# A change to a kernel

A Trainium2 kernel in Tile. Each change is traced through the code before it is run; then its result is given, and at the end why.

## The inputs

From the reference program:

~~~python
D_MODEL = 1024
BATCH = 1
SEQ = 512
DEPTH = 2
DEC_BATCH = 8
DEC_SEQ = 4
PAST_LEN = 2048
PAGE_SIZE = 128
HEAD_DIM = 64
SB_HEADS = 4
SB_WIDTH = SB_HEADS * HEAD_DIM
FOX_HEADS = 4
FOX_WIDTH = FOX_HEADS * HEAD_DIM
SSM_HEADS = 8
SSM_HEAD_DIM = 64
SSM_INNER = SSM_HEADS * SSM_HEAD_DIM
SSM_GROUPS = 2
SSM_STATE = 128
SSM_CONV = 4
SSM_CONV_DIM = SSM_INNER + 2 * SSM_GROUPS * SSM_STATE
SSM_CHUNK = 128
Q_BLOCK = 128
N_BRANCH = 3
FFN_HIDDEN = 4 * D_MODEL
RMS_EPS = 1e-6
NEG_INF = -1e30
DT_MIN = 0.001
DT_MAX = 0.1
SPLIT_SIZES = (SB_WIDTH, SB_WIDTH, SB_WIDTH, FOX_WIDTH, FOX_WIDTH, FOX_WIDTH, FOX_HEADS,
               SSM_INNER, SSM_CONV_DIM, SSM_HEADS, N_BRANCH * D_MODEL)
IN_WIDTH = sum(SPLIT_SIZES)
kernel_name = 'hybrid_stickbreak_ssd_fox_step'
~~~

The reference program's inputs, by name, type and shape:

~~~text
x_prompt: float32 [1, 512, 1024]
x_sample: float32 [8, 4, 1024]
cache_sb_k: float32 [2, 160, 128, 4, 64]
cache_sb_v: float32 [2, 160, 128, 4, 64]
cache_fox_k: float32 [2, 160, 128, 4, 64]
cache_fox_v: float32 [2, 160, 128, 4, 64]
cache_fox_logf: float32 [2, 160, 128, 4]
state_ssm: float32 [2, 8, 8, 64, 128]
state_conv: float32 [2, 8, 3, 1024]
page_table: int32 [8, 16]
norm1_g: float32 [2, 1024]
w_in: float32 [2, 1024, 6156]
b_forget: float32 [2, 4]
conv_w: float32 [2, 4, 1024]
conv_b: float32 [2, 1024]
dt_bias: float32 [2, 8]
a_log: float32 [2, 8]
d_skip: float32 [2, 8]
ssm_norm_g: float32 [2, 512]
w_sb_out: float32 [2, 256, 1024]
w_ssm_out: float32 [2, 512, 1024]
w_fox_out: float32 [2, 256, 1024]
w_o: float32 [2, 1024, 1024]
norm2_g: float32 [2, 1024]
w_up: float32 [2, 1024, 4096]
w_down: float32 [2, 4096, 1024]
final_norm_g: float32 [1024]
~~~

## The kernel

This version passes the check below. Parts that the changes do not touch are left out, as marked.

~~~python
from contextlib import ExitStack
import numpy as np
import concourse.bass as bass
import concourse.tile as tile
from concourse import mybir
F32 = mybir.dt.float32
F32R = mybir.dt.float32r
I32 = mybir.dt.int32
AF = mybir.ActivationFunctionType
OP = mybir.AluOpType
AX = mybir.AxisListType
PSUM = bass.MemoryType.PSUM
DRAM = bass.MemoryType.DRAM
P = 128
D = 1024
KD = D // P
DEPTH = 2
NP = 512
NB = 8
NQ = 4
NS = NB * NQ
T = NP + NS
TH = T // 2
PAST = 2048
PAGE = 128
NPG = PAST // PAGE
HD = 64
HALF = 4 * T
NEG = -1e30
EPS = 1e-6
COL_SB = 0
COL_FX = 768
COL_F = 1536
COL_Z = 1540
COL_XBC = 2052
COL_DT = 3076
COL_GATE = 3084
SLAB_SB, SLAB_FX, SLAB_SMALL, SLAB_Z, SLAB_XBC, SLAB_GATE = 0, 6, 12, 13, 17, 25
LR = NP + 3 + 7 * NB
LA = LR - 3
FFN = 4096
def _constants():
    cols, parts, at = {}, [], 0
    def add(name, a):
        nonlocal at
        b = np.zeros((P, a.shape[1]), np.float32)
        b[:a.shape[0]] = a
        cols[name] = (at, at + a.shape[1])
        parts.append(b)
        at += a.shape[1]
# ... lines 51 to 54 left out
    same = b[:, None] == b[None, :]
# ... lines 56 to 60 left out
    own = rb[:, None] == tb[None, :]
    sb = own & (tq[None, :] < q[:, None])
    fx = own & (tq[None, :] <= q[:, None])
    add("sb01", sb)
    add("sbneg", np.where(sb, 0.0, NEG))
    add("fxneg", np.where(fx, 0.0, NEG))
    add("pick", own & (tq[None, :] == q[:, None]))
    add("qsel", (r[:, None] // 32) == np.arange(4)[None, :])
# ... lines 69 to 71 left out
    sm = (tb[:, None] == tb[None, :]) & (t[:, None] <= t[None, :])
    four = lambda m: np.tile(m, (4, 1))
# ... lines 74 to 83 left out
    add("rep", np.tile(np.eye(P).reshape(P, 4, 1, 32), (1, 1, 4, 1)).reshape(P, 512))
    add("ltri", same & (pg[:, None] < pg[None, :]))
    add("selh", np.arange(4)[:, None] == h[None, :])
    return np.ascontiguousarray(np.concatenate(parts, 1)), cols
def _slabs(w, kb, n):
    depth, rows, columns = w.shape
    w = w.reshape(depth, rows // (kb * P), kb, P, columns // n, n)
    return np.ascontiguousarray(w.transpose(0, 1, 4, 3, 2, 5).reshape(depth, -1, P, kb * n))
PCOL, _at = {}, 0
for _name, _n in (("norm1_g", 8), ("norm2_g", 8), ("conv_w", 32), ("conv_b", 8), ("ssm_norm_g", 4), ("final_norm_g", 8)):
# ... lines 94 to 96 left out
NPC = _at
def _params(inputs):
    g = {n: np.asarray(inputs[n]) for n in ("norm1_g", "norm2_g", "conv_w", "conv_b", "ssm_norm_g", "final_norm_g")}
    pc = np.concatenate([g[n].reshape(-1, P) for n in g]).T
    skip = np.asarray(inputs["d_skip"]).reshape(DEPTH, 4, 2)[:, :, np.arange(P) // 64].transpose(2, 0, 1)
    fb = np.zeros((P, DEPTH, 2), np.float32)
    fb[0:4, :, 0] = np.asarray(inputs["b_forget"]).T
    fb[32:40, :, 0] = np.asarray(inputs["dt_bias"]).T
    fb[32:40, :, 1] = np.asarray(inputs["a_log"]).T
    return np.ascontiguousarray(np.concatenate([pc, skip.reshape(P, -1), fb.reshape(P, -1)], 1))
def _layout(inputs):
    w = np.asarray(inputs["w_in"])
    cols = np.concatenate([np.arange(COL_SB, COL_F), np.arange(COL_F, COL_F + 32), np.arange(COL_DT, COL_DT + 96),
                           np.arange(COL_Z, COL_XBC), np.arange(COL_XBC, COL_DT), np.arange(COL_GATE, w.shape[2])])
    out = {"w_in": _slabs(w[:, :, cols], KD, P)}
    for name, kb, n in (("w_o", KD, P), ("w_up", KD, P), ("w_down", 4, 2 * P), ("w_ssm_out", 4, 2 * P),
                        ("w_sb_out", 2, 4 * P), ("w_fox_out", 2, 4 * P)):
        out[name] = _slabs(np.asarray(inputs[name]), kb, n)
    x = np.concatenate([np.asarray(inputs["x_prompt"]).reshape(NP, D), np.asarray(inputs["x_sample"]).reshape(NS, D)])
    out["x"] = np.ascontiguousarray(x.reshape(2, TH, 2, 4, P).transpose(0, 2, 4, 3, 1))
    h0 = np.asarray(inputs["state_ssm"])
    out["state_ssm"] = np.ascontiguousarray(h0.reshape(DEPTH, 4, 2, 512, P).transpose(0, 1, 4, 2, 3))
    c0 = np.asarray(inputs["state_conv"])
    out["state_conv"] = np.ascontiguousarray(c0.reshape(DEPTH, 24, 8, P).transpose(0, 3, 2, 1))
    out["params"] = _params(inputs)
    for name in ("cache_sb_k", "cache_fox_k"):
        k = np.asarray(inputs[name])
        k = k.reshape(*k.shape[:4], 2, 32)
        out[name] = np.ascontiguousarray(k.transpose(0, 1, 5, 3, 4, 2).reshape(-1, 1024))
    pt = np.asarray(inputs["page_table"])
    p = np.arange(P) // 32
    keys = pt.reshape(2, 4, NPG)[:, p].transpose(1, 2, 0).reshape(P, 2 * NPG)
    values = pt.reshape(NB, 4, 4)[:, :, p].transpose(2, 1, 0).reshape(P, 4 * NB)
    out["page_table"] = np.ascontiguousarray(np.concatenate([keys, values, pt.reshape(P, 1)], 1))
    return out
def _restore(o):
    r = {n: o[n] for n in o if n[:2] in ("p_", "s_")}
    y = o["y"].transpose(0, 4, 1, 3, 2).reshape(T, D)
    r["y_prompt"], r["y_sample"] = y[:NP].reshape(1, NP, D), y[NP:].reshape(NB, NQ, D)
    for n in ("sb_k", "fox_k"):
        k = o[n].transpose(0, 3, 2, 1).reshape(DEPTH, T, 4, HD)
        r["p_" + n], r["s_" + n] = k[:, None, :NP], k[:, NP:].reshape(DEPTH, NB, NQ, 4, HD)
    r["p_ssm"] = o["p_state"].transpose(0, 2, 1).reshape(DEPTH, 1, 8, HD, P)
    r["s_ssm"] = o["s_state"].transpose(0, 1, 3, 4, 2).reshape(DEPTH, NB, 8, HD, P)
    c = o["conv"].transpose(0, 3, 2, 1).reshape(DEPTH, 27, D)
    r["p_conv"], r["s_conv"] = c[:, None, :3], c[:, 3:].reshape(DEPTH, NB, 3, D)
    return tuple(np.ascontiguousarray(r[n]) for n in _RETURNED)
def _trunk(ctx, tc, i, o, cc):
    nc = tc.nc
    act, dve, pool = nc.scalar, nc.vector, nc.gpsimd
    NPOOL = i["cache_sb_v"].shape[1]
    cst = ctx.enter_context(tc.tile_pool(name="cst", bufs=1))
    wp = ctx.enter_context(tc.tile_pool(name="wp", bufs=2))
    hp = ctx.enter_context(tc.tile_pool(name="hp", bufs=11))
    kvp = ctx.enter_context(tc.tile_pool(name="kvp", bufs=9))
    tr = ctx.enter_context(tc.tile_pool(name="tr", bufs=4))
    sm = ctx.enter_context(tc.tile_pool(name="sm", bufs=2))
    ps = ctx.enter_context(tc.tile_pool(name="ps", bufs=1, space=PSUM))
    dr = ctx.enter_context(tc.tile_pool(name="dr", bufs=2, space=DRAM))
    def half(dtype=F32):
        return hp.tile([P, HALF], dtype, tag="half", name="half")
    def blocks(t, n=4):
        return t[:, :n * T].rearrange("p (k t) -> p k t", t=T)
    class Feat:
        def __init__(self, n=KD, dtype=F32, now=True):
            self.n = n
            self.tiles = [blocks(half(dtype)) for _ in range(n // 4 if now else 0)]
        def at(self, k, t0, t1):
            return self.tiles[k // 4][:, k % 4, t0:t1]
    class View:
        def __init__(self, ap):
            self.ap, self.n = ap, ap.shape[1]
        def at(self, k, t0, t1):
            return self.ap[:, k, t0:t1]
    def kv(dtype=F32):
        return kvp.tile([P, 1024], dtype, tag="kv", name="kv")
    def trt():
        return tr.tile([P, 512], F32, tag="tr", name="tr")
    def tst():
        return tr.tile([P, 512], F32, tag="ts", name="ts", bufs=4)
    def gt():
        return tr.tile([P, TH], F32, tag="gt", name="gt", bufs=4)
    def rawt():
        return tr.tile([P, LR], F32, tag="raw", name="raw", bufs=5)
    BANKS = {"g": 2, "z": 2, "t": 1, "o": 1, "s": 1, "a": 1}
    def bank(tag):
        return ps.tile([P, 512], F32, tag=tag, name=tag, bufs=BANKS[tag])
    pe = {"t": 0.0}
    def mm(out, w, x, **kw):
        n = float(np.prod(x.shape[1:]))
        pe["t"] += n * (1 if x.dtype == F32R else 4) * out.shape[0] / P / 2400
        nc.tensor.matmul(out, w, x, **kw)
    def turned(out, x, one):
        pe["t"] += 0.1
        nc.tensor.transpose(out, x, one)
    def weave(*streams):
        live = [dict(g=g, n=n, a=a, b=b, done=0, at=0.0, cond=None) for g, n, a, b in streams]
        while live:
            held = [e for e in live if e["cond"] is None or e["cond"]()]
            ready = [e for e in held if e["at"] <= pe["t"]]
            if not ready:
                pe["t"] = min(e["at"] for e in held)
                continue
            s_ = min(ready, key=lambda e: e["a"] + (e["b"] - e["a"]) * e["done"] / e["n"])
            s_["done"] += 1
            try:
                r = next(s_["g"])
                s_["cond"] = r if callable(r) else None
                s_["at"] = 0.0 if callable(r) else pe["t"] + 0.3 * (r or 0.0)
            except StopIteration:
                live.remove(s_)
    def after(res, key):
        yield lambda: key in res
    def run(g):
        for _ in g:
            pass
    def some(g, n):
        for _ in range(n):
            yield next(g)
    def chain(*gs):
        for g in gs:
            yield from g
    act.preload_act_table_set("natural_log_exp_and_others")
    C = cst.tile([P, cc["reset"][0]], F32, name="C")
# ... lines 221 to 224 left out
    PC = cst.tile([P, NPC + 6 * DEPTH], F32, name="PC")
# ... lines 226 to 228 left out
    nc.gpsimd.dma_start(C[:, :P], i["consts"][:, :P])
    def cv(name, rows=P):
        a, b = cc[name]
        return C[:rows, a:b]
    ident, ones = cv("ident"), cv("ones")
    epsb = cst.tile([P, 1], F32, name="epsb")
    dve.memset(epsb, EPS)
    DSK = PC[:, NPC:NPC + 4 * DEPTH].rearrange("p (l k) -> p l k", l=DEPTH)
    FB = PC[:64, NPC + 4 * DEPTH:].rearrange("p (l n) -> p l n", l=DEPTH)
    sgnb = cst.tile([64, DEPTH], F32, name="sgnb")
    mulc = cst.tile([64, DEPTH], F32, name="mulc")
    idx = [cst.tile([P, 65], I32, name=f"idx{l}") for l in range(DEPTH)]
    def pc(name, l, k):
        c = PCOL[name, l] + k
        return PC[:, c:c + 1]
    def parameters():
        nc.sync.dma_start(C[:, 2 * P:], i["consts"][:, 2 * P:cc["reset"][0]])
        ptl = tr.tile([P, 65], I32, tag="ts", name="ptl", bufs=4)
        setup = trt()
        nc.gpsimd.dma_start(ptl, i["page_table"])
        pages = setup[:, 16:16 + 65]
        dve.tensor_copy(pages, ptl)
        for l in range(DEPTH):
            f = setup[:, 96 + 65 * l:96 + 65 * (l + 1)]
            dve.tensor_scalar(f[:, :64], pages[:, :64], float(l * NPOOL), 32.0, op0=OP.add, op1=OP.mult)
            dve.tensor_scalar(f[:, :64], f[:, :64], cv("rowbase"), None, op0=OP.add)
            dve.tensor_scalar(f[:, 64:], pages[:, 64:], float(l * NPOOL), None, op0=OP.add)
            dve.tensor_copy(idx[l], f)
        for l in range(DEPTH):
            dve.tensor_tensor(sgnb[:, l:l + 1], FB[:, l, 0:1], cv("fsgn", 64), op=OP.mult)
            act.activation(mulc[:, l:l + 1], FB[:, l, 1:2], AF.Exp)
            dve.tensor_scalar(mulc[:, l:l + 1], mulc[:, l:l + 1], -1.0, None, op0=OP.mult)
    krows = {c: i[c] for c in ("cache_sb_k", "cache_fox_k")}
    vrows = {c: i[c].rearrange("l n (s q) h d -> (l n s) (q h d)", q=4) for c in ("cache_sb_v", "cache_fox_v")}
    lrows = i["cache_fox_logf"].rearrange("l n s h -> (l n) (s h)")
    def gather(dst, rows, index):
        nc.gpsimd.indirect_dma_start(dst, None, rows, bass.IndirectOffsetOnAxis(ap=index, axis=0))
    def halves():
        return ((0, 0, TH), (1, TH, T))
    def split(hi, lo, src):
        act.copy(hi, src)
        dve.tensor_tensor(lo, src, hi.bitcast(F32), op=OP.subtract)
    def wsplit(raw, kb, n, keep=False):
        if keep:
            hi, lo = [kv(F32R).rearrange("p (k c) -> p k c", k=kb) for _ in range(2)]
        else:
            hi = wp.tile([P, kb, n], F32R, tag="wh", name="wh")
            lo = wp.tile([P, kb, n], F32R, tag="wl", name="wl")
        act.copy(hi, raw)
        dve.tensor_tensor(lo, raw, hi.bitcast(F32), op=OP.subtract)
        return hi, lo
    def wslab(src, kb, n, keep=False):
        raw = wp.tile([P, kb, n], F32, tag="wr", name="wr", bufs=2)
        nc.sync.dma_start(raw, src.rearrange("p (k c) -> p k c", k=kb))
        return wsplit(raw, kb, n, keep)
    turn = {"n": 0, "tags": ("g",)}
    def unit(w, c0, x, s):
        hi, lo = w
        kb = hi.shape[1]
        t0, t1 = s * TH, (s + 1) * TH
        turn["n"] += 1
        acc = bank(turn["tags"][turn["n"] % len(turn["tags"])])[:, :TH]
        for k in range(kb):
            wh = hi[:, k, c0:c0 + P]
            mm(acc, wh, x[0].at(k, t0, t1), start=k == 0, stop=False)
            mm(acc, wh, x[1].at(k, t0, t1), start=False, stop=False)
        for k in range(kb):
            mm(acc, lo[:, k, c0:c0 + P], x[0].at(k, t0, t1), start=False, stop=k == kb - 1)
        return acc
    def soft(u, src):
        act.activation(u, src, AF.Abs)
        act.activation(u, u, AF.Exp, scale=-1.0)
        act.activation(u, u, AF.Ln, bias=1.0)
    def sigmoid(out, src):
        soft(out, src)
        dve.scalar_tensor_tensor(out, src, 0.0, out, op0=OP.min, op1=OP.subtract)
        act.activation(out, out, AF.Exp)
    def softplus(out, src):
        soft(out, src)
        dve.scalar_tensor_tensor(out, src, 0.0, out, op0=OP.max, op1=OP.add)
    def rsqrt(acc, scale):
        rb = gt()
        act.activation(rb, acc, AF.Ln, scale=scale, bias=epsb)
        act.activation(rb, rb, AF.Exp, scale=-0.5)
        return rb
    def rstd(ssq, scale, n, tag="g"):
        acc = bank(tag)[:, :n]
        mm(acc, ones, ssq)
        return rsqrt(acc, scale)
    def sumsq(ssq, x, k, s):
        src = x.at(k, s * TH, (s + 1) * TH)
        if k == 0:
            act.activation(ssq, src, AF.Square)
        else:
            q = tst()[:, :TH]
            act.activation(q, src, AF.Square)
            dve.tensor_tensor(ssq, ssq, q, op=OP.add)
    def scaled(h, x, gname, l, rb, s):
        t0, t1 = s * TH, (s + 1) * TH
        for k in range(KD):
            u = gt()
            dve.scalar_tensor_tensor(u, x.at(k, t0, t1), pc(gname, l, k), rb, op0=OP.mult, op1=OP.mult)
            split(h[0].at(k, t0, t1), h[1].at(k, t0, t1), u)
    def norm(h, x, gname, l, ssqs, s):
        scaled(h, x, gname, l, rstd(ssqs[s], 1.0 / D, TH, "t"), s)
    def ssq_tiles():
        t = sm.tile([P, T], F32, tag="ssq", name="ssq", bufs=1)
        return t[:, :TH], t[:, TH:], t
    h = Feat(dtype=F32R), Feat(dtype=F32R)
    idle = trt()
    dve.memset(idle, 0.0)
    warm = bank("a")
    for _ in range(5):
# ... lines 342 to 349 left out
    def qkv(res, l, col, h, ko, vo, vT, head):
# ... lines 351 to 353 left out
        vn = tr.tile([P, 5, 256], F32, tag="vn", name="vn", bufs=2)
        qs = sm.tile([P, 2, NS], F32, tag="qs", name="qs")
# ... lines 356 to 383 left out
        nc.sync.dma_start(o["s_" + vo][l].rearrange("b q h d -> (b q) (h d)"), vn[:NS, 4, :])
        res["whole"] = True
    def diag(ap, q0, fill, strict):
        pool.affine_select(ap, ap, pattern=[[-1, P]], compare_op=OP.is_gt if strict else OP.is_ge,
                           fill=fill, base=0, channel_multiplier=1)
    def sb_weights(w, z, n):
        softplus(w[:, :n], z[:, :n])
        diag(w[:, n - P:n], n - P, 0.0, True)
        dve.tensor_tensor_scan(w[:, n - 1::-1] if n == 512 else w[:, :n][:, ::-1],
                               w[:, :n][:, ::-1], w[:, :n][:, ::-1], 0.0, op0=OP.add, op1=OP.bypass)
        dve.tensor_tensor(w[:, :n], z[:, :n], w[:, :n], op=OP.subtract)
        diag(w[:, n - P:n], n - P, NEG, True)
        act.activation(w[:, :n], w[:, :n], AF.Exp)
    def fx_weights(w, z, n, cq, ck):
        dve.scalar_tensor_tensor(w[:, :n], z[:, :n], cq, ck[:, :n], op0=OP.add, op1=OP.subtract)
        diag(w[:, n - P:n], n - P, NEG, False)
        softmax(w[:, :n])
    def softmax(w):
        st = sm.tile([P, 2], F32, tag="st", name="st", bufs=4)
        dve.tensor_reduce(st[:, 0:1], w, axis=AX.X, op=OP.max, negate=True)
        act.activation(w, w, AF.Exp, bias=st[:, 0:1], accum_out=st[:, 1:2])
        dve.reciprocal(st[:, 1:2], st[:, 1:2])
        dve.tensor_scalar(w, w, st[:, 1:2], None, op0=OP.mult)
    def prompt_attention(r, y, weights):
        for c in range(2):
            for b in range(4):
                n = (b + 1) * P
                ws, wts, zs = [], [], [bank("z") for _ in range(2)]
                for e in (1, 0):
                    hr = slice(64 * e, 64 * e + 64)
                    mm(zs[e][:, :n], r["q"][hr, c, b * P:(b + 1) * P], r["kT"][hr, c, :n])
                for e in range(2):
                    ws.append(trt())
                    weights(ws[e], zs[e], n, 2 * c + e, b)
                yield 12.0
                for e in range(2):
                    pt = bank("t")
                    for k in range(b + 1):
                        turned(pt[:, k * P:(k + 1) * P], ws[e][:, k * P:(k + 1) * P], ident)
                    wts.append(trt())
                    act.copy(wts[e][:, :n], pt[:, :n])
                    yield 1.5
                acc = bank("o")[:, :P]
                for k in range(b + 1):
                    for e in range(2):
                        mm(acc[64 * e:64 * e + 64, :], r["vn"][:, k, (2 * c + e) * 64:(2 * c + e) * 64 + 64],
                           wts[e][:, k * P:(k + 1) * P], start=k == 0, stop=k == b)
                act.copy(y[:, c, b * P:(b + 1) * P], acc)
        r["prompt"] = True
    def sample_queries(qs):
        Q = sm.tile([P, 640], F32, tag="Q", name="Q", bufs=1)
        Qs = Q[:, :512].rearrange("p (c u r) -> p c u r", c=4, u=4)
        Qn = Q[:, 512:].rearrange("p (c r) -> p c r", c=4)
        pool.memset(Q, 0.0)
        rep = trt()
        nc.sync.dma_start(rep, i["consts"][:, cc["rep"][0]:cc["rep"][1]])
        b = bank("s")
        for c in range(2):
            for u in range(4):
                mm(b[:, (c * 4 + u) * NS:(c * 4 + u + 1) * NS],
                   rep[:, u * P:(u + 1) * P], qs[:, c, :])
        msk = cv("qsel").unsqueeze(1).unsqueeze(2).to_broadcast([P, 2, 4, 4])
        for c in range(2):
            for u in range(4):
                e = u // 2
                dve.tensor_tensor(
                    Qs[:, c::2, u, e * 16:e * 16 + 16].rearrange("p g (q a) -> p g q a", q=4),
                    b[:, (c * 4 + u) * NS:(c * 4 + u + 1) * NS].rearrange("p (g a q) -> p g q a", g=2, q=4),
                    msk, op=OP.mult)
            for e in range(2):
                r = slice(64 * e, 64 * e + 64)
                act.copy(Qn[r, c::2, e * 16:e * 16 + 16].rearrange("p g (q a) -> p g q a", q=4),
                         qs[r, c, :].rearrange("p (g a q) -> p g q a", g=2, q=4))
        return Qs, Qn
    class Cached:
        def __init__(self, jobs, depth):
            self.jobs, self.tiles, self.depth = list(jobs), [], depth
        def ahead(self, n=None):
            while self.jobs and len(self.tiles) < (self.depth if n is None else n):
                t = kv()
                gather(t, *self.jobs.pop(0))
                self.tiles.append(t)
        def take(self, n):
            self.ahead(n)
            got, self.tiles = self.tiles[:n], self.tiles[n:]
            return got
    def key_jobs(l, kc, c):
        return [(krows[kc], idx[l][:, n:n + 1]) for n in range(8 * c, 8 * c + 8)]
    def value_jobs(l, vc, c):
        return [(vrows[vc], idx[l][:, n:n + 1]) for n in range(32 + NB * c, 32 + NB * (c + 1))]
    def chunk_scores(rows, Qs):
        zb = bank("s")
        for pg in range(4):
            kts = [t.rearrange("p (u j) -> p u j", u=8) for t in rows.take(2)]
            for u in range(4):
                for r in reversed(range(4)):
                    mm(zb[32 * r:32 * r + 32, pg * P:(pg + 1) * P], Qs[:, r, u, :],
                       kts[r // 2][:, (r % 2) * 4 + u, :], start=u == 0, stop=u == 3)
            rows.ahead()
            yield
        return zb
    def regrouped(col):
        b = bank("s")
        mm(b[:, :1], cv("regroup"), col)
        out = sm.tile([P, 1], F32, tag="regroup", name="regroup")
        dve.tensor_copy(out, b[:, :1])
        return out
    def chunk_values(rows, w, acc, first, last):
        wv = w.rearrange("p (n t) -> p t n", t=4)
        b = bank("s")
        for t in range(4):
            turned(b[:, t * P:(t + 1) * P], wv[:, t, :], ident)
        wt = tst()
        act.copy(wt, b)
        yield 1.5
        for g in range(2):
            vs = rows.take(4)
            rows.ahead()
            for t in range(4):
                for a in reversed(range(4)):
                    mm(acc[32 * a:32 * a + 32, g * 256:(g + 1) * 256], wt[:, t * P + a:(t + 1) * P:4],
                       vs[a][:, t * 256:(t + 1) * 256], start=first and t == 0, stop=t == 3 and (first or last and g == 1))
            yield
    def new_scores(Qn, kT):
        zn = bank("s")
        for r in range(4):
            mm(zn[32 * r:32 * r + 32, :NS], Qn[:, r, :], kT[:, r % 2, NP:])
        return zn[:, :NS]
    def new_values(w, vn, stop):
        b = bank("s")
        turned(b[:NS, :P], w, ident)
        wn = gt()[:NS, :P]
        act.copy(wn, b[:NS, :P])
        acc = bank("a")
        for a in range(4):
            mm(acc[32 * a:32 * a + 32, :], wn[:, a::4],
               vn[:NS, 4, :].unsqueeze(1).to_broadcast([NS, 2, 256]), start=True, stop=stop)
        return acc
    def sample_output(os_, y):
        b = bank("s")
        for u in range(4):
            turned(b[:, u * P:(u + 1) * P], os_[:, u * P:(u + 1) * P], ident)
        bv = b.rearrange("p (g c a k h q) -> p g c k h a q", g=2, c=2, a=4, k=2, h=4)
        ys = y[:, :, NP:].rearrange("p c (g n) -> p c g n", g=2)
        for c in range(2):
            for e in range(2):
                hr = slice(64 * e, 64 * e + 64)
                for g in range(2):
                    act.copy(ys[hr, c, g, :].rearrange("p (a q) -> p a q", q=4), bv[hr, g, c, g, 2 * c + e])
    def sb_sample(l, r, y):
        k, v = "cache_sb_k", "cache_sb_v"
        jobs = key_jobs(l, k, 3)
        for c in (2, 1, 0):
            jobs += key_jobs(l, k, c) + value_jobs(l, v, c + 1)
        rows = Cached(jobs + value_jobs(l, v, 0), 7)
        rows.ahead()
        Qs, Qn = sample_queries(r["qs"])
        zn = sm.tile([P, NS], F32, tag="zn", name="zn", bufs=1)
        act.copy(zn, new_scores(Qn, r["kT"]))
        sn = sm.tile([P, NS], F32, tag="sn", name="sn", bufs=1)
        softplus(sn, zn)
        dve.tensor_tensor(sn, sn, cv("sb01"), op=OP.mult)
        dve.tensor_tensor_scan(sn[:, ::-1], sn[:, ::-1], sn[:, ::-1], 0.0, op0=OP.add, op1=OP.bypass)
        dve.tensor_tensor(zn, zn, sn, op=OP.subtract)
        dve.tensor_tensor(zn, zn, cv("sbneg"), op=OP.add)
        act.activation(zn, zn, AF.Exp)
        later = sm.tile([P, 1], F32, tag="later", name="later")
        dve.tensor_copy(later, sn[:, 0:1])
        w = acc = None
        for c in (3, 2, 1, 0):
            zb = yield from chunk_scores(rows, Qs)
            z, sc = tst(), tst()
            act.copy(z, zb)
            softplus(sc, z)
            dve.tensor_tensor_scan(sc[:, ::-1], sc[:, ::-1], sc[:, ::-1], later, op0=OP.add, op1=OP.bypass)
            later = sm.tile([P, 1], F32, tag="later", name="later")
            dve.tensor_copy(later, sc[:, 0:1])
            dve.tensor_tensor(z, z, sc, op=OP.subtract)
            act.activation(z, z, AF.Exp)
            yield
            if c == 3:
                yield lambda: "whole" in r
                acc = new_values(zn, r["vn"], False)
            else:
                yield from chunk_values(rows, w, acc, False, False)
            w = z
        yield 5.0
        yield from chunk_values(rows, w, acc, False, True)
        out = tst()
        dve.tensor_copy(out, acc)
        sample_output(out, y)
        r["sample"] = True
    def fx_sample(l, r, y, sq):
        k, v = "cache_fox_k", "cache_fox_v"
        jobs = key_jobs(l, k, 0)
        for c in (1, 2, 3):
            jobs += key_jobs(l, k, c) + value_jobs(l, v, c - 1)
        rows = Cached(jobs + value_jobs(l, v, 3), 7)
        rows.ahead()
        Qs, Qn = sample_queries(r["qs"])
        ckd, tt, selh = cache_cums(l)
        cn, cq = fox_sample_cums(sq["new"], tt, selh)
        zn = sm.tile([P, NS], F32, tag="zn", name="zn", bufs=1)
        dve.scalar_tensor_tensor(zn, new_scores(Qn, r["kT"]), cq, cn, op0=OP.add, op1=OP.subtract)
        dve.tensor_tensor(zn, zn, cv("fxneg"), op=OP.add)
        def column(tag):
            return sm.tile([P, 1], F32, tag=tag, name=tag)
        least, total = column("low"), column("total")
        dve.tensor_reduce(least, zn, axis=AX.X, op=OP.max, negate=True)
        act.activation(zn, zn, AF.Exp, bias=least, accum_out=total)
        out = tst()
        w = scale = ck = None
        def values():
            acc = bank("a")
            yield from chunk_values(rows, w, acc, True, True)
            dve.scalar_tensor_tensor(out, out, regrouped(scale), acc, op0=OP.mult, op1=OP.add)
        for c in range(4):
            if c % 2 == 0:
                ck = kv()
                for g in range(2):
                    for h in range(4):
                        src = ckd[4 * g:4 * g + 4, h, c * 4:c * 4 + 8].rearrange("a g s -> a (g s)")
                        nc.sync.dma_start(ck[g * 64 + h * 16:g * 64 + h * 16 + 16, :],
                                          src.unsqueeze(0).to_broadcast([4, 4, 1024]))
            zb = yield from chunk_scores(rows, Qs)
            z = tst()
            dve.scalar_tensor_tensor(z, zb, cq, ck[:, (c % 2) * 512:(c % 2) * 512 + 512], op0=OP.add, op1=OP.subtract)
            was, least, part, new, sum_ = least, column("low"), column("part"), column("scale"), total
            total = column("total")
            dve.tensor_reduce(part, z, axis=AX.X, op=OP.max, negate=True)
            dve.tensor_tensor(least, was, part, op=OP.min)
            act.activation(new, was, AF.Exp, scale=-1.0, bias=least)
            act.activation(z, z, AF.Exp, bias=least, accum_out=part)
            dve.scalar_tensor_tensor(total, sum_, new, part, op0=OP.mult, op1=OP.add)
            yield
            if c == 0:
                dve.tensor_copy(out, new_values(zn, r["vn"], True))
            else:
                yield from values()
            w, scale = z, new
        yield 5.0
        yield from values()
        dve.reciprocal(total, total)
        dve.tensor_scalar(out, out, regrouped(total), None, op0=OP.mult)
        sample_output(out, y)
        r["sample"] = True
    def small_rows(res, l, h):
        w = wslab(i["w_in"][l, SLAB_SMALL], KD, P)
        rows = half()[:, :T]
        u = rawt()[:64, :T]
        v = rawt()[:64, :T]
# ... lines 635 to 641 left out
        dve.tensor_scalar(u, v, mulc[:, l:l + 1], None, op0=OP.mult)
        dve.tensor_tensor_scan(rows[:64], reset, u, 0.0, op0=OP.mult, op1=OP.add)
        dve.tensor_copy(rows[64:96], u[:32])
        dve.tensor_copy(rows[96:128], v[32:64])
        dram = dr.tile([40, T], F32, tag="rowsd", name="rowsd")
        nc.sync.dma_start(dram, rows[:40])
        tok = sm.tile([P, 5, 32], F32, tag="tok", name="tok", bufs=1)
        for j in range(5):
            b = bank("t")
            chunk_turned(b[:, :P], rows, j)
            dve.tensor_copy(tok[:, j, :].rearrange("p (a b) -> p a b", b=8),
                            b[:, :P].rearrange("p (a b) -> p a b", b=32)[:, :, :8])
        with nc.allow_non_contiguous_dma(reason="four values per token"):
            nc.sync.dma_start(o["p_fox_logf"][l, 0].rearrange("(j p) h -> p j h", p=P), tok[:, :4, 16:20])
            nc.sync.dma_start(o["s_fox_logf"][l].rearrange("b q h -> (b q) h"), tok[:NS, 4, 16:20])
        new = sm.tile([4, NS], F32, tag="new", name="new")
        dve.tensor_copy(new, rows[:4, NP:])
        res.update(new=new, rowsd=dram, tok=tok)
    def cache_cums(l):
        tri = tst()[:, :2 * P]
        nc.sync.dma_start(tri, i["consts"][:, cc["ltri"][0]:cc["selh"][1]])
        lg = kv()[:, :512]
        gather(lg, lrows, idx[l][:, 64:65])
        lv = lg.rearrange("p (s h) -> p h s", h=4)
        cu = kv()[:, :512]
        c3 = cu.rearrange("p (h s) -> p h s", h=4)
        for h in range(4):
            dve.tensor_tensor_scan(c3[:, h, :], lv[:, h, :], lv[:, h, :], 0.0, op0=OP.add, op1=OP.bypass)
        tot = sm.tile([P, 8], F32, tag="tot", name="tot")
        dve.tensor_copy(tot[:, 0:4], c3[:, :, P - 1])
        b = bank("s")
        mm(b[:, 0:4], tri[:, :P], tot[:, 0:4])
        dve.tensor_copy(tot[:, 4:8], b[:, 0:4])
        for h in range(4):
            dve.tensor_scalar(c3[:, h, :], c3[:, h, :], tot[:, 4 + h:5 + h], None, op0=OP.add)
        dram = dr.tile([NB, 4, NPG, P], F32, tag="ckd", name="ckd")
        for h in range(4):
            nc.sync.dma_start(dram[:, h], c3[:, h, :])
        bt = bank("s")
        mm(bt[:4, :NB], tot[:, 0:4], cv("bones"))
        tt = sm.tile([4, NB], F32, tag="tt", name="tt")
        dve.tensor_copy(tt, bt[:4, :NB])
        return dram, tt, tri[:32, P:]
    def fox_sample_cums(new, tt, selh):
        cs = sm.tile([32, NS], F32, tag="cs", name="cs", bufs=1)
# ... lines 687 to 692 left out
        cn = sm.tile([P, NS + 1], F32, tag="cn", name="cn", bufs=1)
        dve.tensor_copy(cn[:, :NS], b[:, :NS])
        tmp = sm.tile([P, NS], F32, tag="ctmp", name="ctmp", bufs=1)
# ... lines 696 to 698 left out
    def conv_state(l):
        cs = rawt()[:, :KD * 51].rearrange("p (k n) -> p k n", n=51)
        with nc.allow_non_contiguous_dma(reason="three values per batch and feature"):
            nc.sync.dma_start(cs[:, :, :24], i["state_conv"][l])
        return cs
    def samp(ap, off):
        return ap[:, off:off + 7 * NB].rearrange("p (b n) -> p b n", n=7)
    def xbc(res, l, h, cs):
# ... lines 707 to 709 left out
        for m in range(8):
# ... lines 711 to 733 left out
            b2 = b1 + 7 * (NB - 1)
            q7 = lambda ap: ap[:, b1:b2].rearrange("p (b n) -> p b n", n=7)[:, :, :4]
            dve.tensor_tensor(dst[:, NP:T - 4].rearrange("p (b n) -> p b n", n=4), q7(acc), q7(s), op=OP.mult)
            dve.tensor_tensor(dst[:, T - 4:], acc[:, b2:b2 + 4], s[:, b2:b2 + 4], op=OP.mult)
            yield
        with nc.allow_non_contiguous_dma(reason="three values per batch and feature"):
            nc.sync.dma_start(o["conv"][l], co)
        res["conv"] = True
    def gate_unit(w, h, s, out):
        c = gt()
        act.copy(c, unit(w, 0, h, s))
        sigmoid(out, c)
        return c
    def zgate(res, l, h):
        yield lambda: "ssd" in res
        y = res["y"]
        for m in range(4):
            w = wslab(i["w_in"][l, SLAB_Z + m], KD, P)
            for s, t0, t1 in halves():
                sg = gt()
                c = gate_unit(w, h, s, sg)
                dve.tensor_tensor(sg, c, sg, op=OP.mult)
                dve.tensor_tensor(y[:, m, t0:t1], y[:, m, t0:t1], sg, op=OP.mult)
                yield
        res["gate"] = True
    def chunk_turned(out, x, j):
        if j < 4:
            turned(out, x[:, j * P:(j + 1) * P], ident)
        else:
            for p0 in range(0, P, NS):
                mm(out[p0:p0 + NS], x[:, NP:], ident)
    def heads(t, n):
        return t.rearrange("p (h l) -> p h l", l=n)
    def token_layout(xf, tok, j, te):
        x0, x1 = xf.tiles
        b = bank("z")
        for k in range(4):
            chunk_turned(b[:, k * P:(k + 1) * P], x0[:, k], j)
        xd = rawt()[:, :512]
        dtb = tok[:, j, 24:32].unsqueeze(2).to_broadcast([P, 8, 64])
        dve.tensor_tensor(xd.rearrange("p (h d) -> p h d", d=64), b.rearrange("p (h d) -> p h d", d=64),
                          dtb, op=OP.mult)
# ... lines 776 to 784 left out
    def parted(x, name):
        c = cv(name)
        hi = rawt()[:, :x.shape[1]]
        act.copy(hi.bitcast(F32R), x)
        act.activation(hi, hi, AF.Identity, scale=c[:, 1:2])
        out = rawt()[:, :x.shape[1]].bitcast(F32R)
        dve.scalar_tensor_tensor(out, x, c[:, 0:1], hi, op0=OP.mult, op1=OP.add)
        return out
    def ssd_prompt(l, sq):
        x0, x1 = sq["xa"].tiles
        tok, dram = sq["tok"], sq["rowsd"]
        y = x0
        sq["y"] = y
        st = None
        for c in range(4):
            t0 = c * P
            ab = heads(kv(), P)
            nc.sync.dma_start(ab, dram[32:40, t0:t0 + P].partition_broadcast(P))
            seg = heads(kv(), P)
            acol = tok[:, c, 8:16].unsqueeze(2).to_broadcast([P, 8, P])
            dve.tensor_tensor(seg, ab, acol, op=OP.subtract)
            te = sm.tile([P, 16], F32, tag="te", name="te")
            dve.tensor_copy(te[:, 0:8], seg[:, :, P - 1])
            act.activation(te[:, 0:8], te[:, 0:8], AF.Exp)
            pool.affine_select(seg, seg, pattern=[[0, 8], [1, P]], compare_op=OP.is_ge, fill=NEG, base=0,
                               channel_multiplier=-1)
            act.activation(seg, seg, AF.Exp)
            act.activation(ab, ab, AF.Exp)
            dve.tensor_copy(te[:, 8:16], ab[:, :, P - 1])
            yield
            xd, xe, bt = token_layout(sq["xa"], tok, c, te[:, 0:8])
            yield
            b = bank("z")
            for g in range(2):
                mm(b[:, g * P:(g + 1) * P], x1[:, g, t0:t0 + P], x1[:, 2 + g, t0:t0 + P])
            for g in range(2):
                hs = slice(4 * g, 4 * g + 4)
                dve.tensor_tensor(seg[:, hs], seg[:, hs],
                                  b[:, g * P:(g + 1) * P].unsqueeze(1).to_broadcast([P, 4, P]), op=OP.mult)
                if c:
                    pool.tensor_tensor(ab[:, hs], ab[:, hs],
                                      x1[:, 2 + g, t0:t0 + P].unsqueeze(1).to_broadcast([P, 4, P]), op=OP.mult)
            yield
            acc = bank("o")
            for k in range(4):
                for e in range(2):
                    h = 2 * k + e
                    d = acc[64 * e:64 * e + 64, k * P:(k + 1) * P]
                    mm(d, xd[:, h * 64:(h + 1) * 64], seg[:, h, :], start=True, stop=c == 0)
                    if c:
                        mm(d, st[:, h * 64:(h + 1) * 64], ab[:, h, :], start=False, stop=True)
            for k in range(4):
                dve.scalar_tensor_tensor(y[:, k, t0:t0 + P], x0[:, k, t0:t0 + P], DSK[:, l, k:k + 1],
                                         acc[:, k * P:(k + 1) * P], op0=OP.mult, op1=OP.add)
            b = bank("z")
            for g in range(2):
                mm(b[:, g * 256:(g + 1) * 256], bt[:, g * P:(g + 1) * P], xe[:, g * 256:(g + 1) * 256])
            ns = rawt()[:, :512]
            if c == 0:
                dve.tensor_copy(ns, b)
            else:
                dve.tensor_tensor(ns.rearrange("p (h d) -> p h d", d=64), st.rearrange("p (h d) -> p h d", d=64),
                                  te[:, 8:16].unsqueeze(2).to_broadcast([P, 8, 64]), op=OP.mult)
                dve.tensor_tensor(ns, ns, b, op=OP.add)
            st = ns
            yield
        nc.sync.dma_start(o["p_state"][l], st)
        yield
    def ssd_sample(l, sq):
        def state(bh):
            t = kv().rearrange("p (b m) -> p b m", b=2)
            nc.sync.dma_start(t, i["state_ssm"][l, bh])
            return t
        x0, x1 = sq["xa"].tiles
        y, tok, dram = sq["y"], sq["tok"], sq["rowsd"]
        nxt = state(0)
        A = rawt()
        ab = heads(A[:, :256], NS)
        nc.sync.dma_start(ab, dram[32:40, NP:].partition_broadcast(P))
        seg = heads(A[:, 256:512], NS)
        acol = tok[:, 4, 8:16].unsqueeze(2).to_broadcast([P, 8, NS])
        dve.tensor_tensor(seg, ab, acol, op=OP.subtract)
        te = sm.tile([P, 16], F32, tag="te", name="te")
# ... lines 868 to 873 left out
        act.activation(ab, ab, AF.Exp)
        xd, xe, bt = token_layout(sq["xa"], tok, 4, te[:, 0:8])
        b = bank("z")
        for g in range(2):
# ... lines 878 to 887 left out
        ts = sm.tile([P, 4, NS], F32, tag="tsum", name="tsum", bufs=1)
        act.copy(ts, yd)
        xe, bt = parted(xe, "xpart"), parted(bt, "bpart")
        ys = sm.tile([P, 256], F32, tag="ysum", name="ysum", bufs=1)
# ... lines 892 to 932 left out
        for k in range(4):
            dve.scalar_tensor_tensor(y[:, k, NP:], x0[:, k, NP:], DSK[:, l, k:k + 1], ts[:, k, :],
                                     op0=OP.mult, op1=OP.add)
        sq["ssd"] = True
    def ssm_norm(l, sq):
        yield lambda: "gate" in sq
        y = sq["y"]
        out = [Feat(4, F32R), Feat(4, F32R)]
        for s, t0, t1 in halves():
            for g in range(2):
                ssq = gt()
                for k in range(2):
                    sumsq(ssq, View(y[:, 2 * g:2 * g + 2]), k, s)
                yield 1.5
                rb = rstd(ssq, 1.0 / 256, TH)
                for k in (2 * g, 2 * g + 1):
                    u = gt()
                    dve.scalar_tensor_tensor(u, y[:, k, t0:t1], pc("ssm_norm_g", l, k), rb, op0=OP.mult, op1=OP.mult)
                    split(out[0].at(k, t0, t1), out[1].at(k, t0, t1), u)
        sq["out"] = out
    def gate_slab(l, br, m):
        return wslab(i["w_in"][l, SLAB_GATE + br * KD + m], KD, P)
    def first_gates(l, br, h, mixed, ms):
        for m in ms:
            if m % 4 == 0:
                mixed.tiles.append(blocks(half()))
            w = gate_slab(l, br, m)
            for s, t0, t1 in halves():
                gate_unit(w, h, s, mixed.at(m, t0, t1))
                yield
    def first_branch(l, wname, kb, y, mixed, wait):
        yield from wait
        y = y()
        per = 8 // kb
        for m in range(KD):
            if m % per == 0:
                w = wslab(i[wname][l, m // per], kb, per * P)
            for s, t0, t1 in halves():
                b = unit(w, (m % per) * P, y, s)
                dve.tensor_tensor(mixed.at(m, t0, t1), mixed.at(m, t0, t1), b, op=OP.mult)
                yield
    def mix(l, br, wname, kb, y, h, mixed, wait=(), out=None, gates=None):
        per = 8 // kb
        def project(m, s, sg):
            t0, t1 = s * TH, (s + 1) * TH
            b = unit(w["b"], (m % per) * P, y, s)
            dve.tensor_tensor(sg, sg, b, op=OP.mult)
            if out is None:
                dve.tensor_tensor(mixed.at(m, t0, t1), mixed.at(m, t0, t1), sg, op=OP.add)
            else:
                dve.tensor_tensor(sg, mixed.at(m, t0, t1), sg, op=OP.add)
                split(out[0].at(m, t0, t1), out[1].at(m, t0, t1), sg)
        w, todo = {}, []
        for m, s in [(m, s) for m in range(KD) for s in range(2)]:
            if gates and m < gates.n:
                sg = gates.at(m, s * TH, (s + 1) * TH)
            else:
                if s == 0:
                    w["g"] = gate_slab(l, br, m)
                sg = gt()
                gate_unit(w["g"], h, s, sg)
            if m == 0 and s == 1:
                yield from wait
                y = y()
            if todo:
                project(*todo.pop())
            if s == 0 and m % 4 == 0:
                for f in out or ():
                    f.tiles.append(blocks(half(F32R)))
            if s == 0 and m % per == 0:
                w["b"] = wslab(i[wname][l, m // per], kb, per * P)
            todo.append((m, s, sg))
            yield
        project(*todo.pop())
    def branch(y, c0):
        t = half(F32R)[:, :4 * T].rearrange("p (k t) -> p k t", t=T)
        out = View(t[:, 0:2]), View(t[:, 2:4])
        for k in range(2):
            split(out[0].at(k, 0, T), out[1].at(k, 0, T), y[:, c0 + k, :])
        return out
# ... lines 1013 to 1015 left out
            def up(w, m, s):
                t0, t1 = s * TH, (s + 1) * TH
                a = unit(w, 0, h, s)
                r = gt()
                act.activation(r, a, AF.Relu)
                act.activation(r, r, AF.Square)
                split(u[0].at(m, t0, t1), u[1].at(m, t0, t1), r)
            def down(w, m, s):
                t0, t1 = s * TH, (s + 1) * TH
                b = unit(w, (m % 2) * P, u, s)
                dve.tensor_tensor(x.at(m, t0, t1), x.at(m, t0, t1), b, op=OP.add)
                if f == 7:
                    sumsq(ssqs[s], x, m, s)
# ... lines 1029 to 1035 left out
            def slab(m):
                w[m // 2] = wslab(i["w_down"][l, 4 * f + m // 2], 4, 2 * P, f == 7)
            if f < 7:
                for m in range(KD):
                    if m % 2 == 0:
                        slab(m)
                    for s in range(2):
                        down(w[m // 2], m, s)
            else:
                for s in range(2):
                    for m in range(KD):
                        if s == 0 and m % 2 == 0:
                            slab(m)
                        down(w[m // 2], m, s)
                        if s == 1 and m == 1:
                            ready(0)
        ready(1)
    for l in range(DEPTH):
        if l:
            xd = dr.tile([2, P, 4, T], F32, tag="xd", name="xd")
            for u in range(2):
                nc.sync.dma_start(xd[u], x.tiles[u])
        sb, fx, sq = {}, {}, {}
        y = blocks(half())
        gsb = qkv(sb, l, SLAB_SB, h, "sb_k", "sb_v", y[:, 0:2], 3)
        gfx = qkv(fx, l, SLAB_FX, h, "fox_k", "fox_v", y[:, 2:4], 2)
        if l:
            turn["tags"] = ("g",)
        run(some(gsb, 4))
        if not l:
            parameters()
        run(some(gsb, 4))
        cs = conv_state(l)
        ssb = sb_sample(l, sb, y[:, 0:2])
        ckp = {}
        def fxw(w, z, n, hd, b):
            if hd % 2 == 0 and b == 0:
                ckp["t"] = kv().rearrange("p (h t) -> p h t", h=2)
                nc.sync.dma_start(ckp["t"], sq["rowsd"][hd:hd + 2, :NP].partition_broadcast(P))
            fx_weights(w, z, n, sq["tok"][:, b, hd:hd + 1], ckp["t"][:, hd % 2, :])
        sfx = fx_sample(l, fx, y[:, 2:4], sq)
        mixed, fg = Feat(now=False), Feat(4, now=False)
        main = chain(gsb, small_rows(sq, l, h), xbc(sq, l, h, cs), gfx, first_gates(l, 1, h, mixed, range(5)),
                     zgate(sq, l, h), first_gates(l, 1, h, mixed, range(5, KD)),
                     first_branch(l, "w_ssm_out", 4, lambda: sq["out"], mixed, after(sq, "out")),
                     mix(l, 0, "w_sb_out", 2, lambda: branch(y, 0), h, mixed,
                         chain(after(sb, "prompt"), after(sb, "sample"))),
                     first_gates(l, 2, h, fg, range(4)))
        weave((main, 112, 0, 112),
              (chain(after(sq, "conv"), ssd_prompt(l, sq), ssd_sample(l, sq), ssm_norm(l, sq)), 35, 32, 55),
              (chain(after(sb, "whole"), prompt_attention(sb, y[:, 0:2], lambda w, z, n, hd, b: sb_weights(w, z, n))),
               25, 15, 55),
              (ssb, 35, 1, 59),
              (chain(after(fx, "whole"), after(sq, "tok"), after(sb, "sample"), after(sq, "ssd"), sfx), 35, 60, 104),
              (chain(after(fx, "whole"), after(sq, "tok"), prompt_attention(fx, y[:, 2:4], fxw)), 25, 60, 96))
        turn["tags"] = ("g", "z")
        m2 = Feat(now=False), Feat(now=False)
        run(mix(l, 2, "w_fox_out", 2, lambda: branch(y, 2), h, mixed, out=m2, gates=fg))
        x = Feat()
        for u in range(2):
            if l:
                nc.sync.dma_start(x.tiles[u], xd[u])
            else:
                for s in range(2):
                    nc.sync.dma_start(x.tiles[u][:, :, s * TH:(s + 1) * TH], i["x"][s, u])
        ssqs = ssq_tiles()
        h = Feat(now=False), Feat(now=False)
        def merge(w, m, s):
            t0, t1 = s * TH, (s + 1) * TH
            a = unit(w, 0, m2, s)
            dve.tensor_tensor(x.at(m, t0, t1), x.at(m, t0, t1), a, op=OP.add)
            sumsq(ssqs[s], x, m, s)
        ws = {}
        for m in range(4):
            w = wslab(i["w_o"][l, m], KD, P)
            for s in range(2):
                merge(w, m, s)
        for s in range(2):
            for m in range(4, KD):
                if s == 0:
                    ws[m] = wslab(i["w_o"][l, m], KD, P, True)
                merge(ws[m], m, s)
                if s == 1 and m == 4:
                    for u in range(2):
                        h[u].tiles += [blocks(half(F32R)) for _ in range(2)]
                    norm(h, x, "norm2_g", l, ssqs, 0)
        norm(h, x, "norm2_g", l, ssqs, 1)
        ssqs = ssq_tiles()
        if l + 1 < DEPTH:
            hn = Feat(now=False), Feat(now=False)
            def ready(s):
                if s == 0:
                    for u in range(2):
                        hn[u].tiles += [blocks(half(F32R)) for _ in range(2)]
                norm(hn, x, "norm1_g", l + 1, ssqs, s)
            mlp(l, h, x, ssqs, ready)
            h = hn
            continue
        def ready(s):
# ... lines 1135 to 1148 left out
_INS = ["x", "cache_sb_k", "cache_sb_v", "cache_fox_k", "cache_fox_v", "cache_fox_logf", "state_ssm", "state_conv",
        "page_table", "w_in", "w_sb_out", "w_ssm_out", "w_fox_out", "w_o", "w_up", "w_down", "params"]
_OUTS = [("y", (2, 2, P, 4, TH)), ("sb_k", (DEPTH, P, 2, T)), ("fox_k", (DEPTH, P, 2, T)),
         ("p_state", (DEPTH, P, 512)), ("s_state", (DEPTH, 4, P, 2, 512)), ("conv", (DEPTH, P, 8, 27))]
for _g, _b, _t in (("p_", 1, NP), ("s_", NB, NQ)):
    _OUTS += [(_g + "sb_v", (DEPTH, _b, _t, 4, HD)), (_g + "fox_v", (DEPTH, _b, _t, 4, HD)),
              (_g + "fox_logf", (DEPTH, _b, _t, 4))]
_RETURNED = ["y_prompt", "y_sample"] + [_g + n for _g in ("p_", "s_") for n in (
    "sb_k", "sb_v", "fox_k", "fox_v", "fox_logf", "ssm", "conv")]
def kernel(**inputs):
    import concourse.bacc as _bacc
# ... lines 1160 to 1164 left out
    for name in _INS + ["consts"]:
        a = consts if name == "consts" else laid[name] if name in laid else np.ascontiguousarray(inputs[name])
        arrays[f"in_{name}_dram"] = a
        ins[name] = nc.dram_tensor(f"in_{name}_dram", a.shape, mybir.dt.from_np(a.dtype), kind="ExternalInput").ap()
    for n, (name, shape) in enumerate(_OUTS):
        outs[name] = nc.dram_tensor(f"out_{n}_dram", shape, F32, kind="ExternalOutput").ap()
    with tile.TileContext(nc, schedule_with_timeline_sim=True) as tc:
        with ExitStack() as ctx:
            _trunk(ctx, tc, ins, outs, cc)
    r = _run(nc, [arrays], core_ids=[0])
    return _restore({name: np.asarray(r.results[0][f"out_{n}_dram"]) for n, (name, _) in enumerate(_OUTS)})
~~~

## The check

Each version is built for the chip and then run in the instruction-level simulator with its race detector on. The run must end, and the outputs must be finite and agree with the reference within bounds. A version can fail by a data race, a semaphore race, a deadlock, NaN or inf, wrong values, a read of memory that it has not written, or a refusal by the build. The simulator fills memory that was never written with NaN and refuses most reads of bytes that still belong to an earlier tile. Tile gives a tile its slot at its first write; tiles of one tag take their slots in the order in which the code first writes them, while other ready work may be reordered; a deadlock over slots is found when the kernel is built. The race detector takes semaphore waits and drains, with what follows from them, as order. Queue order serves between TensorE's matmuls and transposes, except in the row-tile case below; on another engine it does not order a compute instruction's write after an earlier compute instruction's read, whatever the distance. It also counts as data races, when nothing orders them, two engines on one PSUM bank and 32-partition quadrant, reads included; two matmuls from different row tiles of one tiling mode into one bank and quadrant; and two Pool instructions in which different Q7 cores both read or both write the same 16 partitions, the cores being counted from each operand's start partition. A wait on an engine's compute instruction covers its earlier compute instructions. Most reads of SBUF or PSUM bytes last written under another tensor's name are refused, padding included.

## Change 1, to the kernel above

~~~diff
--- before.py
+++ after.py
@@ -148,7 +148,7 @@
     cst = ctx.enter_context(tc.tile_pool(name="cst", bufs=1))
     wp = ctx.enter_context(tc.tile_pool(name="wp", bufs=2))
     hp = ctx.enter_context(tc.tile_pool(name="hp", bufs=11))
-    kvp = ctx.enter_context(tc.tile_pool(name="kvp", bufs=9))
+    kvp = ctx.enter_context(tc.tile_pool(name="kvp", bufs=4))
     tr = ctx.enter_context(tc.tile_pool(name="tr", bufs=4))
     sm = ctx.enter_context(tc.tile_pool(name="sm", bufs=2))
     ps = ctx.enter_context(tc.tile_pool(name="ps", bufs=1, space=PSUM))
@@ -170,6 +170,8 @@
             return self.ap[:, k, t0:t1]
     def kv(dtype=F32):
         return kvp.tile([P, 1024], dtype, tag="kv", name="kv")
+    def cached(dtype=F32):
+        return kvp.tile([P, 1024], dtype, tag="cached", name="cached", bufs=5)
     def trt():
         return tr.tile([P, 512], F32, tag="tr", name="tr")
     def tst():
@@ -270,7 +272,7 @@
         dve.tensor_tensor(lo, src, hi.bitcast(F32), op=OP.subtract)
     def wsplit(raw, kb, n, keep=False):
         if keep:
-            hi, lo = [kv(F32R).rearrange("p (k c) -> p k c", k=kb) for _ in range(2)]
+            hi, lo = [t.rearrange("p (k c) -> p k c", k=kb) for t in (cached(F32R), kv(F32R))]
         else:
             hi = wp.tile([P, kb, n], F32R, tag="wh", name="wh")
             lo = wp.tile([P, kb, n], F32R, tag="wl", name="wl")
@@ -460,7 +462,7 @@
             self.jobs, self.tiles, self.depth = list(jobs), [], depth
         def ahead(self, n=None):
             while self.jobs and len(self.tiles) < (self.depth if n is None else n):
-                t = kv()
+                t = cached()
                 gather(t, *self.jobs.pop(0))
                 self.tiles.append(t)
         def take(self, n):
@@ -535,7 +537,7 @@
         jobs = key_jobs(l, k, 3)
         for c in (2, 1, 0):
             jobs += key_jobs(l, k, c) + value_jobs(l, v, c + 1)
-        rows = Cached(jobs + value_jobs(l, v, 0), 7)
+        rows = Cached(jobs + value_jobs(l, v, 0), 5)
         rows.ahead()
         Qs, Qn = sample_queries(r["qs"])
         zn = sm.tile([P, NS], F32, tag="zn", name="zn", bufs=1)
@@ -578,7 +580,7 @@
         jobs = key_jobs(l, k, 0)
         for c in (1, 2, 3):
             jobs += key_jobs(l, k, c) + value_jobs(l, v, c - 1)
-        rows = Cached(jobs + value_jobs(l, v, 3), 7)
+        rows = Cached(jobs + value_jobs(l, v, 3), 5)
         rows.ahead()
         Qs, Qn = sample_queries(r["qs"])
         ckd, tt, selh = cache_cums(l)
@@ -1081,13 +1083,14 @@
                      mix(l, 0, "w_sb_out", 2, lambda: branch(y, 0), h, mixed,
                          chain(after(sb, "prompt"), after(sb, "sample"))),
                      first_gates(l, 2, h, fg, range(4)))
-        weave((main, 112, 0, 112),
-              (chain(after(sq, "conv"), ssd_prompt(l, sq), ssd_sample(l, sq), ssm_norm(l, sq)), 35, 32, 55),
-              (chain(after(sb, "whole"), prompt_attention(sb, y[:, 0:2], lambda w, z, n, hd, b: sb_weights(w, z, n))),
-               25, 15, 55),
-              (ssb, 35, 1, 59),
-              (chain(after(fx, "whole"), after(sq, "tok"), after(sb, "sample"), after(sq, "ssd"), sfx), 35, 60, 104),
-              (chain(after(fx, "whole"), after(sq, "tok"), prompt_attention(fx, y[:, 2:4], fxw)), 25, 60, 96))
+        with tc.manual_schedule(engines={mybir.EngineType.PE}):
+            weave((main, 112, 0, 112),
+                  (chain(after(sq, "conv"), ssd_prompt(l, sq), ssd_sample(l, sq), ssm_norm(l, sq)), 35, 32, 55),
+                  (chain(after(sb, "whole"), prompt_attention(sb, y[:, 0:2], lambda w, z, n, hd, b: sb_weights(w, z, n))),
+                   25, 15, 55),
+                  (ssb, 35, 1, 59),
+                  (chain(after(fx, "whole"), after(sq, "tok"), after(sb, "sample"), after(sq, "ssd"), sfx), 35, 60, 104),
+                  (chain(after(fx, "whole"), after(sq, "tok"), prompt_attention(fx, y[:, 2:4], fxw)), 25, 60, 96))
         turn["tags"] = ("g", "z")
         m2 = Feat(now=False), Feat(now=False)
         run(mix(l, 2, "w_fox_out", 2, lambda: branch(y, 2), h, mixed, out=m2, gates=fg))
~~~

### Trace

1. The hunks in order.
 - Pool `kvp`: default `bufs` goes from 9 to 4, which sizes tag "kv".
 - New `cached()`: tag "cached" in the same pool, `[P, 1024]`, 5 slots.
 - `wsplit(keep=True)`: `hi` comes from "cached", `lo` from "kv".
 - `Cached.ahead`: gathers land in "cached".
 - `sb_sample` and `fx_sample`: depth goes from 7 to 5.
 - `weave(...)` of each layer runs inside `tc.manual_schedule(engines={mybir.EngineType.PE})`. The streams and their numbers are unchanged.

2. Space and types. A slot is 1024 x 4 = 4096 bytes per partition. Before there were 9 slots, now 4 + 5 = 9, so the total does not grow. `cached(F32R)` has the same 4-byte shape that `kv(F32R)` had, and `act.copy(hi, raw)` writes it before any matmul. `hi` is rearranged with `k=kb`: 8 x 128 for `w_o` and 4 x 256 for `w_down`, both 1024. In `ahead`, `gather(t, *self.jobs.pop(0))` writes the whole tile under its own name before `take` hands it out. No new operand is left unwritten.

3. Do the kept slabs fit? In the merge loop `ws[m]` is built for m = 4..7 at s = 0, and all four are read again at s = 1. That is 4 tiles of "cached" (of 5) and 4 of "kv" (of 4). No printed line takes a "kv" tile between m = 4 and the last read, and `norm` takes `gt` and `half` tiles. In `mlp`, `slab(m)` with `f == 7` runs for m = 0, 2, 4, 6: again 4 and 4. Its first write waits for the `w_o` slabs, whose last readers are earlier PE instructions. The printed part has exactly enough slots. What the final-layer `ready` takes is left out.

4. Can the gather window stall for ever? At the first trip `rows.ahead()` fills tiles 0..4. `chunk_scores` does `take(2)`, issues 4 x 4 matmuls on tiles 0 and 1, and only then calls `rows.ahead()`, which gathers 5 and 6 into the released slots. A page needs two tiles and five are there.

 A values trip is tighter: `vs = rows.take(4)` leaves one tile, and `rows.ahead()` comes before the matmuls and asks for 4 more. That names 9 live tiles over 5 slots. Is a matmul behind those gathers? The 16 matmuls read `vs`, already gathered, and `wt`, copied before the yield. They need none of the new tiles. The four gathers wait for the matmuls, and the matmuls do not wait for them. The second `g` takes the remaining tile and three of the new ones, all gathered by then. At the last trip `jobs` is empty and `ahead` does nothing.

5. Do the two sample streams or the kept slabs interleave on "cached"? `sfx` follows `after(sb, "sample")`, and `r["sample"] = True` is the last line of `sb_sample`. The kept slabs of step 3 are made after the weave. The printed users of the tag are therefore sequential, and its first writes follow the order of consumption.

6. Tag "kv" with four slots. `ssd_prompt` holds `ab` and `seg` across yields: 2. In the next chunk both are past their last traced read. `ssd_sample` starts with `nxt = state(0)`; its further tiles are left out. `fxw` holds one `ckp["t"]` per `c`, and the second is made when every reader of the first has been issued. `cache_cums` takes `lg` and `cu` with no yield and finishes with them; then `ck` is one tile per two chunks, replaced at c = 2 after the read at c = 1. The peak in the fox phase is `ckp` + `lg` + `cu` = 3, later `ckp` + `ck` = 2. `sfx` waits for `after(sq, "ssd")`, so `ssd_sample` does not overlap it. If the fox prompt meets `ssd_prompt`, the count is 3. Whether the left-out `qkv` holds a tile of this tag is not printed.

7. PE now keeps trace order. Can a PE instruction wait for a bank whose release needs a later one? Tag "z": `prompt_attention` takes two banks and `weights` reads both before its yield; `token_layout` and the products in `ssd_prompt` issue their reads before yielding. Tag "t": `turned` then `act.copy` without a yield. Tag "o": `acc` is read before the next yield in both printed users. Tag "s": `zb` is held over the yields of `chunk_scores`, but its printed users all lie in the sample streams, which are sequential. Tag "a": `acc` of `sb_sample` is held long, and the next user is `fx_sample`. The bank use of `ssd_sample` in the left-out lines is not known.

8. The same question for SBUF tiles. Tag "tr": each prompt stream holds two `ws`; `wts[0]` is written after the transposes of `ws[0]`, so two streams hold four of four. Tag "ts": in the sample streams `w`, `z`, `sc` give 3, and `wt` follows the last read of `sc`. Tag "gt": `mix` holds two `sg` and one `c`, and `new_values` adds a short one.

 Tag "half": `ssm_norm` takes two more halves while `h`, `y`, `mixed` and the attention operands live. Could `first_branch` matmuls come in PE order before the prompt matmuls that free a half? That depends on tiles of the left-out `qkv` and `xbc` lines, so it stays open.

9. Data hazards. A fixed PE order only removes freedom; the waits on tiles are still generated. In this kernel PSUM tiles of two tags never share a bank, and the row-tile order `reversed(range(4))` is untouched. Within the PE the skill's tensor page states that matmuls start and complete in program order, so the accumulations in `acc` keep their sums. Values do not change, since depth and slots alter only timing.

10. Weighing. No printed line makes a race, an unwritten read or a space overflow. The only live danger is a build deadlock through the fixed PE order or the four "kv" slots, in unseen holders. The riskiest new access is the gather in `ahead` ahead of the value matmuls; it is closed by `vs = rows.take(4)`, whose tiles are already gathered and free the slots. The forecast is a pass, with deadlock as the alternative.

Verdict before the run: it passes the check (chance of passing: 70 in 100).

### Result

The version passed the check.

## Why change 1 passed

A near version deadlocked:

~~~text
DeadlockException: Deadlock detected!
Tile Q_16056 (needed by I-16057, InstMemset from kernel.py::437) is waiting for a slot of tag 'Q' (without tag= or offset=, a tile's tag is its name) of pool 'sm' (bufs=1); all of that tag's slots are held by Q_12323.
Tile cached_12384 (needed by I-12387, InstDMACopy from kernel.py::265) is waiting for a slot of tag 'cached' (without tag= or offset=, a tile's tag is its name) of pool 'kvp' (bufs=5); all of that tag's slots are held by cached_12303, cached_12307, cached_12311, cached_12315, cached_12319.
[cut]
~~~

From that version to this one:

~~~diff
--- before.py
+++ after.py
@@ -171,4 +171,6 @@
     def kv(dtype=F32):
         return kvp.tile([P, 1024], dtype, tag="kv", name="kv")
+    def cached(dtype=F32):
+        return kvp.tile([P, 1024], dtype, tag="cached", name="cached", bufs=5)
     def trt():
         return tr.tile([P, 512], F32, tag="tr", name="tr")
@@ -271,5 +273,5 @@
     def wsplit(raw, kb, n, keep=False):
         if keep:
-            hi, lo = [kv(F32R).rearrange("p (k c) -> p k c", k=kb) for _ in range(2)]
+            hi, lo = [t.rearrange("p (k c) -> p k c", k=kb) for t in (cached(F32R), kv(F32R))]
         else:
             hi = wp.tile([P, kb, n], F32R, tag="wh", name="wh")
@@ -461,5 +463,5 @@
         def ahead(self, n=None):
             while self.jobs and len(self.tiles) < (self.depth if n is None else n):
-                t = kvp.tile([P, 1024], F32, tag="cached", name="cached", bufs=5)
+                t = cached()
                 gather(t, *self.jobs.pop(0))
                 self.tiles.append(t)
~~~

The tight place is the kept slabs. `ws[m]` for m = 4 to 7 is built at s = 0 and read again at s = 1, so four `hi` and four `lo` tiles live at once. `for t in (cached(F32R), kv(F32R))` puts four in "cached" (5 slots) and four in "kv" (4 slots). The kernel before the change held all eight in "kv" with 9 slots.

The near version also had four "kv" slots but drew both tiles from `kv(F32R)`. After m = 4 and 5 those slots are full. The slab for m = 6 waits for the s = 1 readers of `ws[4]`. Those need an accumulator bank that alternates between "g" and "z"; (m = 4, s = 1) uses the tag of (m = 6, s = 0) and comes after it. The cycle closes.

The message, which is cut, names "Q" and "cached" waiters. Likely these are the second layer's early gathers and `pool.memset(Q, 0.0)`, which need little, filled their slots and stopped behind the stuck first layer; the "kv" waiter is not in the printed part.

The deciding rule is the check's, that first writes within a tag follow code order; a tile's slot is freed only after all its readers. The deadlock left no program for a chip.

The trace in hindsight. The forecast was right. Step 3 decided it: "again 4 and 4" against 5 and 4 slots is the count that the near version broke.

Step 8 is false in "`w`, `z`, `sc` give 3, and `wt` follows the last read of `sc`" where it covers `fx_sample`, which has no `sc`; it holds `out`, `w` and `z`, and `wt` follows the last read of `w`. For `sb_sample` the step holds. Step 9 is false in "the row-tile order `reversed(range(4))`": those loops step the output partitions, `zb[32 * r:32 * r + 32, ...]` and `acc[32 * a:32 * a + 32, ...]`, while their operands span all 128 partitions, so they order column tiles.

Steps 3, 6, 7 and 8 left `ready`, `qkv`, `ssd_sample` and `xbc` open. The pass settles that those holders cause no build deadlock.

To carry over. When a pool tag's slots are split or cut, count every user that keeps tiles alive across a later loop, kept weight slabs included, against the new slot count; then check whether the releasing readers come after the blocked write in another tag's order.
